# A change to a kernel

A Trainium2 kernel in raw Bass. Each change is traced through the code before it is run; then its result is given, and at the end why.

## The inputs

From the reference program:

~~~python
D_MODEL = 1024
BATCH = 1
SEQ = 1024
DEPTH = 1
DEC_BATCH = 8
DEC_SEQ = 16
PAST_LEN = 512
CHUNK = 64
HEAD_DIM = 64
A_HEADS = 8
A_KV_HEADS = 2
A_GROUP = A_HEADS // A_KV_HEADS
WINDOW = 128
WINDOW_CHUNKS = WINDOW // CHUNK
B_HEADS = 4
B_VDIM = 2 * HEAD_DIM
N_MEM = 256
X_HEADS = 4
X_HEAD_DIM = D_MODEL // X_HEADS
D_FF = 4 * D_MODEL
ROPE_THETA = 10000.0
EPS = 1e-6
Q_BLOCK = 128
A_Q = A_HEADS * HEAD_DIM
A_KV = A_KV_HEADS * HEAD_DIM
B_QK = B_HEADS * 2 * HEAD_DIM
B_V = B_HEADS * B_VDIM
D_IN = A_Q + 2 * A_KV + 2 * B_QK + B_V
D_MIX = A_Q + B_V
kernel_name = "hybrid_swa_sink_diffattn_stream_step"
_drawn_inputs = setup_inputs
def setup_inputs(seed: int = 0) -> dict:
    key = jax.random.key(seed)
    ks = jax.random.split(key, 32)
    f32 = jnp.float32
    nrm = lambda k, shape, scale: jax.random.normal(k, shape, f32) * scale
    gain = lambda k, shape: 1.0 + 0.02 * jax.random.normal(k, shape, f32)
    return {
        "x_prompt": nrm(ks[0], (BATCH, SEQ, D_MODEL), 1.0),
        "x_sample": nrm(ks[1], (DEC_BATCH, DEC_SEQ, D_MODEL), 1.0),
        "cache_swa_k": nrm(ks[2], (DEPTH, DEC_BATCH, WINDOW, A_KV_HEADS, HEAD_DIM), 1.0),
        "cache_swa_v": nrm(ks[3], (DEPTH, DEC_BATCH, WINDOW, A_KV_HEADS, HEAD_DIM), 1.0),
        "cache_diff_k": nrm(ks[4], (DEPTH, DEC_BATCH, PAST_LEN, B_HEADS, 2, HEAD_DIM), 1.0),
        "cache_diff_v": nrm(ks[5], (DEPTH, DEC_BATCH, PAST_LEN, B_HEADS, B_VDIM), 1.0),
        "cache_mem_k": nrm(ks[6], (DEPTH, DEC_BATCH, N_MEM, X_HEADS, X_HEAD_DIM), 1.0),
        "cache_mem_v": nrm(ks[7], (DEPTH, DEC_BATCH, N_MEM, X_HEADS, X_HEAD_DIM), 1.0),
        "mem_prompt": nrm(ks[8], (BATCH, N_MEM, D_MODEL), 1.0),
        "g_attn": gain(ks[9], (DEPTH, D_MODEL)),
        "w_in": nrm(ks[10], (DEPTH, D_MODEL, D_IN), D_MODEL ** -0.5),
        "a_sinks": nrm(ks[11], (DEPTH, A_HEADS), 1.0),
        "lam_q1": nrm(ks[12], (DEPTH, HEAD_DIM), 0.1),
        "lam_k1": nrm(ks[13], (DEPTH, HEAD_DIM), 0.1),
        "lam_q2": nrm(ks[14], (DEPTH, HEAD_DIM), 0.1),
        "lam_k2": nrm(ks[15], (DEPTH, HEAD_DIM), 0.1),
        "g_subln": gain(ks[16], (DEPTH, B_VDIM)),
        "w_out": nrm(ks[17], (DEPTH, D_MIX, D_MODEL), D_MIX ** -0.5),
        "g_mem": gain(ks[18], (DEPTH, D_MODEL)),
        "w_xkv": nrm(ks[19], (DEPTH, D_MODEL, 2 * D_MODEL), D_MODEL ** -0.5),
        "g_cross": gain(ks[20], (DEPTH, D_MODEL)),
        "w_xq": nrm(ks[21], (DEPTH, D_MODEL, D_MODEL), D_MODEL ** -0.5),
        "w_xo": nrm(ks[22], (DEPTH, D_MODEL, D_MODEL), D_MODEL ** -0.5),
        "g_mlp": gain(ks[23], (DEPTH, D_MODEL)),
        "w_up": nrm(ks[24], (DEPTH, D_MODEL, D_FF), D_MODEL ** -0.5),
        "w_down": nrm(ks[25], (DEPTH, D_FF, D_MODEL), D_FF ** -0.5),
        "g_final": gain(ks[26], (D_MODEL,)),
    }
def setup_inputs(seed=0):
    import zlib
    import numpy as np
    out = dict(_drawn_inputs(seed))
    spreads = {}
    factors = {'g_attn': 2.848,
     'a_sinks': 8.0,
     'lam_q2': 8.0,
     'g_subln': 5.172,
     'g_mem': 2.902,
     'g_cross': 8.0,
     'g_mlp': 3.461,
     'g_final': 2.788}
    for name, (base, spread) in spreads.items():
        noise = np.random.default_rng([zlib.crc32(name.encode()), seed]).standard_normal(out[name].shape)
        drawn = base * np.exp(spread * noise) if base else spread * noise
        out[name] = __import__('jax').numpy.asarray(drawn.astype(out[name].dtype))
    for name, factor in factors.items():
        out[name] = (out[name] * factor).astype(out[name].dtype)
    return out
~~~

## The kernel

This version passes the check below. Parts that the changes do not touch are left out, as marked.

~~~python
from contextlib import ExitStack
import concourse.bass as bass
from concourse import mybir
F32 = mybir.dt.float32
F32R = mybir.dt.float32r
ALU = mybir.AluOpType
ACT = mybir.ActivationFunctionType
AX = mybir.AxisListType
P = 128
D = 1024
KD = D // P
SEQ, DECB, DECS = 1024, 8, 16
PT = SEQ // P
TT = PT + 1
TOK = TT * P
# ... lines 16 to 19 left out
UC = 256
UE = KD * UC
DFF = 4 * D
GF = 2
NG = DFF // (GF * P)
# ... lines 25 to 44 left out
I_X = I_D2 + len(HEADS_2)
# ... lines 46 to 135 left out
def build(nc, a, o):
    ctx = ExitStack()
    with ctx:
# ... lines 139 to 155 left out
        def sem(name):
            return ctx.enter_context(nc.semaphore(name))
# ... lines 158 to 177 left out
        rstd = sb("rstd", [P, 40])
# ... lines 179 to 228 left out
        (qx_stage,), (p_x, pt_x, zx, oc), (sq, hid_lo, hs_lo, h8_hi, h8_lo) = region(
            [("qx_stage", [P, 4, CH], F32)],
            [("p_x", [P, 2, 512], F32), ("pt_x", [P, 2, 512], F32), ("zx", [P, KD, DECB, 32], F32),
             ("oc", [P, 2, 256], F32)],
            [("sq", [P, GF, TOK], F32), ("hid_lo", [P, 2, 4 * P], F32R), ("hs_lo", [P, 3, 2, P], F32R),
             ("h8_hi", [P, GF, P], F32R), ("h8_lo", [P, GF, P], F32R)])
# ... lines 235 to 265 left out
        banks = ctx.enter_context(nc.psum_tensor("banks", [P, 8 * 512], F32))
        ps = [banks[:, 512 * i:512 * i + 512] for i in range(8)]
# ... lines 268 to 281 left out
        s_gain = sem("s_gain")
        s_sq = sem("s_sq")
        s_var = sem("s_var")
        s_rstd = sem("s_rstd")
# ... lines 286 to 353 left out
        s_relu = sem("s_relu")
        s_square = sem("s_square")
# ... lines 356 to 361 left out
        s_hhi = sem("s_hhi")
        s_hlo = sem("s_hlo")
        s_pv = sem("s_pv")
        s_pa = sem("s_pa")
# ... lines 366 to 372 stand in the diff
        U_IN, U_KV, U_OUT, U_XQ, U_XO, U_MLP = 0, 9, 17, 21, 25, 29
        units = ([cols(a["w_in"][0], c) for c in UNIT_ORDER] + [cols(a["w_xkv"][0], c) for c in range(8)]
                 + [cols(a[w][0], c) for w in ("w_out", "w_xq", "w_xo") for c in range(4)])
        assert len(units) == U_MLP
        Q_IN, Q_XQ = 0, Q_OUT + 4 * TT
        Q_XO = Q_XQ + 24
        Q_END = Q_XO + 4 * TT
# ... lines 380 to 385 stand in the diff
            return u % 2
        def wview(buf, u):
            return buf[:, wslot(u), :].rearrange("p (k n) -> p k n", k=KD)
# ... lines 389 to 412 left out
        def bank_of(q):
            if Q_BESIDE <= q < Q_OUT:
                return ps[beside_bank(q)][:, 0:UC]
            return ps[q % 4][:, 0:UC]
        def roped_turn(q):
            u, t = divmod(q - Q_IN, TT)
            return 8 * (u - 1) + t if u in (1, 2) and t < PT else None
        def roped_out(n):
            return ps[4 + n % 4][:, 0:2 * P].rearrange("p (h t) -> p h t", h=2)
        def roped_sets(n):
            slot = 2 if n < PT else 0
            cs = slice((n % PT) * P, (n % PT + 1) * P)
# ... lines 425 to 440 left out
        def stores(q):
# ... lines 442 to 445 left out
            if q >= Q_KV:
                c, t = divmod(q - Q_KV, MT)
                dst = mem_k if c < 4 else mem_v
                return [(dst[t * P:(t + 1) * P, (c % 4) * UC:(c % 4 + 1) * UC], slice(0, UC))]
# ... lines 450 to 467 left out
            dst = p_dst[rows] if t < PT else s_dst
# ... lines 469 to 499 left out
        def scores_before(i, j):
            first = I_X if i >= I_X else 0
            return max((H_AT[m] + k + 1 for m in range(first, i) for k in range(HALVES[STEPS[m][0]])
# ... lines 503 to 509 left out
        def prepared_on(i, j):
            on = [n for n, (m, _, b) in enumerate(PREP_LIST) if I_D2 <= m < i < I_X and b in score_banks(i, j)]
# ... lines 512 to 533 left out
        def out_bank(i):
            if i >= I_X:
                return ps[6 + i % 2]
            return ps[6][:, 0:256]
        def sample_columns(xt, pair):
            return xt[:, :, SEQ + 32 * pair:SEQ + 32 * pair + 32].rearrange("p (h b) t -> p b h t", b=2)
        def turned_back(i):
            return out_bank(i)[:, 0:256].rearrange("p (b h t) -> p b h t", b=2, h=4)
        PHASES = ((None, 0, I_X), (-2, I_X, I_END))
        U_VEC, U_ACT, U_SS, U_HID = 19, 12, 12, 7
# ... lines 544 to 549 stand in the diff
            view = buf.rearrange("p f (q r t) -> p f q r t", q=2, r=2)
            return {"a11": view[:, 0, :, 0, :], "s3": view[:, 0, :, 1, :], "a12": view[:, 1, :, 0, :],
                    "a22": view[:, 1, :, 1, :], "s1": tail[:, 0], "s2": tail[:, 1], "s4": tail[:, 2]}
        end_hi, end_lo = (x[:, 0, 0:1024].rearrange("p (f n) -> p f n", f=2) for x in (xt_hi, xt_lo))
        end_s_hi, end_s_lo = (x[:, 1, 0:768].rearrange("p (m q t) -> p m q t", m=3, q=2) for x in (xt_hi, xt_lo))
        HID = (hid_at(hid_hi, hs_hi), hid_at(hid_lo, hs_lo))
        HID_END = (hid_at(end_hi, end_s_hi), hid_at(end_lo, end_s_lo))
        DOWN = tuple({"b11": d[:, 0, :], "t2": d[:, 1, :], "b21": d[:, 2, :], "b22": d[:, 3, :],
                      "t1": e[:, 0, :], "t3": e[:, 1, :], "t4": e[:, 2, :]}
# ... lines 559 to 561 left out
        def _(sp):
# ... lines 563 to 571 left out
            def load_gain(name):
                g = a[name] if name == "g_final" else a[name][0]
                sp.dma_start(gain[:, :], g.partition_broadcast(P)).then_inc(s_gain, 16)
            def x_tile(t):
                return x_prompt[t * P:(t + 1) * P, :] if t < PT else x_sample
            def load_constants():
                sp.dma_start(pick[:, :], a["c_pick"]).then_inc(s_const, 16)
                sp.dma_start(side[:, :], a["c_side"]).then_inc(s_const, 16)
                for n, name in enumerate(("lam_q1", "lam_k1", "lam_q2", "lam_k2")):
# ... lines 581 to 623 left out
            def load_head_queries_keys(hd):
# ... lines 625 to 629 left out
                for dst, src in ((head_q, q_diff_d[0:SEQ, cs]), (head_k, dk_p[:, cs])):
                    sp.dma_start(dst, src.rearrange("(t p) n -> p t n", p=P)).then_inc(s_head_in[hd % 2], 16)
# ... lines 632 to 638 left out
            sp.wait_ge(s_av, PT)
# ... lines 640 to 728 left out
            sp.wait_ge(s_xs, norm_no(F_N3))
# ... lines 730 to 785 left out
            with sp.Fori(0, NG - 2) as i:
                sp.wait_ge(s_uplo, i * 2 + 2)
                load_up(i + 2)
                sp.wait_ge(s_downlo, i * 2 + 3)
# ... lines 790 to 799 stand in the diff
        def _(pool):
            pool.memset(mhalf[:, :], -0.5).then_inc(s_mhalf, 1)
            pool.wait_ge(s_mhalf, 1)
            def rsqrt(f):
                n = norm_no(f)
                pool.wait_ge(s_sq, n + 1)
                pool.tensor_scalar(rstd[:, n:n + 1], sumsq[:, n:n + 1], 1.0 / D, EPS, ALU.mult, ALU.add).then_inc(s_var, 1)
                pool.wait_ge(s_var, n + 1)
                pool.tensor_tensor(rstd[:, n:n + 1], rstd[:, n:n + 1], mhalf[:, 0:1], ALU.pow).then_inc(s_rstd, 1)
            def store(q):
                pool.wait_ge(s_evac, q + 1)
                src = stage if q < Q_XQ else qx_stage
                for dst, part in stores(q):
                    staged = src[:, q % 4, part]
                    if len(dst.shape) == 3 and dst.shape[0] == P:
                        staged = staged.rearrange("p (g d) -> p g d", d=HD)
                    pool.dma_start(dst, staged).then_inc(s_store[q % 4], 16)
            for t in range(TT):
                rsqrt(F_N1 + t)
# ... lines 819 to 822 left out
            for dst, src in ((sk_s, "cache_swa_k"), (sv_s, "cache_swa_v")):
                old = a[src].rearrange("l b s h d -> (l b) s (h d)")
                pool.dma_start(dst[:, 0:P - DECS, :], old[:, DECS:P, :]).then_inc(s_cache, 16)
            def rsqrt_mem():
                cs = slice(mem_no(0), mem_no(MT))
                pool.wait_ge(s_msq, MT)
                pool.tensor_scalar(rstd[:, cs], sumsq[:, cs], 1.0 / D, EPS, ALU.mult, ALU.add).then_inc(s_mvar, 1)
                pool.wait_ge(s_mvar, 1)
                pool.tensor_tensor(rstd[:, cs], rstd[:, cs], mhalf[:, 0:MT], ALU.pow).then_inc(s_mrstd, 1)
            def head_scale(i):
# ... lines 833 to 835 left out
                pool.tensor_scalar(ovar[:, k, 0:1], osum[:, k, 0:1], 1.0 / P, EPS, ALU.mult, ALU.add).then_inc(s_ovar, 1)
# ... lines 837 to 839 left out
                pool.tensor_tensor(oscale[:, k:k + 1], orstd[:, k, 0:1], rden[:, k, 0:1], ALU.mult).then_inc(s_oscale, 1)
            def store_heads(i):
                kind, x, y = STEPS[i]
                k = slot_of(i)
                if kind == "swa":
                    pool.wait_ge(s_out, i + 1)
                    dst = mix_d[x * P:(x + 1) * P, 0:512].rearrange("p (v j d) -> p v j d", v=2, j=2)[:, :, y, :]
                    pool.dma_start(dst, ostage[:, k, :].rearrange("p (v d) -> p v d", v=2)).then_inc(s_ostore[k], 16)
                    return
                pool.wait_ge(s_ofin, DIFF_NO[i] + 1)
                dst = mix_d[y * P:(y + 1) * P, 512 + x * P:512 + (x + 1) * P]
                pool.dma_start(dst, ostage[:, k, 0:dst.shape[1]]).then_inc(s_ostore[k], 16)
# ... lines 852 to 867 left out
            pool.tensor_scalar(ovar8[:, :], osum8[:, :], 1.0 / P, EPS, ALU.mult, ALU.add).then_inc(s_mix8v, 1)
# ... lines 869 to 873 left out
            for hd in range(4):
                dst = mix_d[SEQ:TOK, 512 + hd * P:512 + (hd + 1) * P].rearrange("(h b q) d -> h q b d", h=2, q=DECS)
                for n in range(2):
                    pool.dma_start(dst[n], o8_rows[n][32 * hd:32 * hd + DECS]).then_inc(s_mix8d, 16)
            for t in range(TT):
                rsqrt(F_N2 + t)
            for q in range(Q_XQ, Q_XO):
                store(q)
            for t in range(TT):
                rsqrt(F_N3 + t)
            def add_copied(g, n, t):
                pool.wait_ge(s_copied, g * U_ACT + (n + 1))
                dst = h[:, t, 0:512]
                pool.tensor_tensor(dst, dst, added[:, n % 2, :], ALU.add).then_inc(s_padd, 1)
            def add_phase(g, phase):
                t = 4 * phase
                for n, tile in enumerate((t, t + 2, t, t + 1, t + 2, t + 3)):
                    if n >= 2:
                        pool.wait_ge(s_padd, g * U_ACT + (6 * phase + n))
                    add_copied(g, 6 * phase + n, tile)
# ... lines 894 to 905 stand in the diff
        @block.scalar
        def _(act):
            def copy(out, in_, **kw):
                return nc.scalar.activation(out, in_, ACT.Copy, **kw)
            def split_hi(u):
# ... lines 911 to 913 left out
                copy(w_hi[:, wslot(u), :], w_raw[:, u % 2, :]).then_inc(s_whi, 1)
            def square(f):
                n = norm_no(f)
                if f < F_MIX:
                    act.wait_ge(s_x[f % 4], 16 * (f // 4 + 1))
                if f >= 2:
                    act.wait_ge(s_tr, 2 * min(f - 1, F_FIN))
                if f >= F_FIN + 2:
                    act.wait_ge(s_sq, n - 1)
                nc.scalar.activation(scaled[:, f % 2, :], feed_source(f), ACT.Square,
                                     accum_out=sumsq[:, n:n + 1]).then_inc(s_sq, 1)
            def turned_hi(f, tok):
                for j in range(2):
                    n = 2 * f + j
                    act.wait_ge(s_tr, n + 1)
                    copy(xt_hi[:, 4 * j:4 * j + 4, tok:tok + P],
                         ps[4 + (n + 2) % 4].rearrange("p (k t) -> p k t", k=4)).then_inc(s_xhi, 1)
# ... lines 931 to 934 left out
            def roped_hi(q):
                n = roped_turn(q)
                if n is not None:
                    act.wait_ge(s_rt, n + 1)
                    copy(roped_sets(n)[0], roped_out(n), scale=1.0 if n < PT else HD ** -0.5).then_inc(s_rthi, 1)
# ... lines 940 to 942 left out
            def first_hi(c):
                act.wait_ge(s_raw_part[c] if c < 3 else s_raw[0], 16)
                cs = slice(512 * c, 512 * c + 512)
                copy(w_hi[:, 0, cs], w_raw[:, 0, cs]).then_inc(s_whi_part if c < 3 else s_whi, 1)
            def second_hi(c):
                act.wait_ge(s_raw[1], 16)
                cs = slice(512 * c, 512 * c + 512)
                copy(w_hi[:, 1, cs], w_raw[:, 1, cs]).then_inc(s_whi_part if c < 3 else s_whi, 1)
            def split_hi_parts(u, parts):
# ... lines 952 to 954 left out
                for c in parts:
# ... lines 956 to 959 left out
                    copy(w_hi[:, wslot(u), cs], w_raw[:, u % 2, cs]).then_inc(s_whi if c == 3 else s_whp, 1)
# ... lines 961 to 991 left out
            def prep_out(n):
# ... lines 993 to 1009 left out
                elif what == "mem":
                    t, j = divmod(k, 2)
                    copy(xm_hi[:, 4 * j:4 * j + 4, t * P:(t + 1) * P], blocks).then_inc(s_memhi, 1)
                    return
                elif what == "head":
                    hd, g = divmod(k, 4)
                    dst = (q_hi if g < 2 else k_hi)[hd]
# ... lines 1017 to 1038 left out
            def turned_out(i):
                kind, x, y = STEPS[i]
                dst = turned[:, i % 2, :] if i < I_X else pt_x[:, i % 2, :]
# ... lines 1042 to 1080 left out
            def out_act(i):
# ... lines 1082 to 1090 left out
                if kind == "crosss":
                    act.wait_ge(s_oct, x + 1)
                    copy(sample_columns(xt_hi, x), turned_back(i)).then_inc(s_ohi, 1)
# ... lines 1094 to 1158 left out
            def up_half_hi(g, half):
# ... lines 1160 to 1163 left out
                copy(w_hi[:, 1, cs], w_raw[:, 1, cs]).then_inc(s_uphi, 1)
            def down_unit_hi(g):
# ... lines 1166 to 1168 left out
                else:
                    act.wait_ge(s_pv, g * U_VEC)
                copy(down_hi, down_raw).then_inc(s_downhi, 1)
                act.wait_ge(s_tdown, g * 3 + 3)
                copy(w3_hi[:, 0:2, :], t_odd)
                copy(w3_hi[:, 2, :], t_four).then_inc(s_downhi, 1)
            def relu(g, c):
                act.wait_ge(s_up, g * 3 + (c + 1))
                src = banks[:, 1024 * (c % 2):1024 * (c % 2) + 1024].rearrange("p (b n) -> p b n", b=2)
                nc.scalar.activation(sq[:, :, c * CH:(c + 1) * CH], src[:, :, 0:CH], ACT.Relu).then_inc(s_relu, 1)
            def squared(g, c):
                act.wait_ge(s_relu, g * 3 + (c + 1))
                cs = slice(c * CH, (c + 1) * CH)
                nc.scalar.activation(sq[:, :, cs], sq[:, :, cs], ACT.Square).then_inc(s_square, 1)
            def hidden_free(g, n):
                if not (isinstance(g, int) and g == 0):
                    act.wait_ge(s_hlo, g * U_HID + (n - U_HID))
            def pair_hi(g, q):
                act.wait_ge(s_mix_hid, g * U_SS + (4 * q + 2))
                cs = slice(2 * P * q, 2 * P * q + 2 * P)
                copy(hid_hi[:, :, cs], sq[:, :, cs]).then_inc(s_hhi, 1)
                act.wait_ge(s_mix_hid, g * U_SS + (4 * q + 4))
                copy(hs_hi[:, :, q, :], s_tmp[:, :, q, :]).then_inc(s_hhi, 1)
            def batch_hi(g, last):
                act.wait_ge(s_mix_hid, g * U_SS + 10)
                copy(end_hi if last else hid_hi, sq[:, :, 4 * P:8 * P]).then_inc(s_hhi, 1)
                act.wait_ge(s_mix_hid, g * U_SS + 12)
                copy(end_s_hi if last else hs_hi, s_tmp).then_inc(s_hhi, 1)
            def single_hi(g):
                if not (isinstance(g, int) and g == 0):
                    act.wait_ge(s_pv, g * U_VEC)
                copy(h8_hi, sq[:, :, SEQ:TOK]).then_inc(s_hhi, 1)
            def product_out(g, n):
                act.wait_ge(s_pa, g * U_ACT + (n + 1))
                if not (isinstance(g, int) and g == 0 and n < 2):
# ... lines 1204 to 1218 stand in the diff
                    act.wait_ge(s_tr, 2 * (F_N3 + TT))
                else:
                    act.wait_ge(s_pa, g * U_ACT)
                pair_hi(g, 0)
                hidden_free(g, 6)
                relu(g, 1)
                squared(g, 1)
                pair_hi(g, 1)
            def group(g):
                up_half_hi(g + 1, 0)
                product_out(g, 0)
                product_out(g, 1)
# ... lines 1231 to 1233 left out
                squared(g, 2)
                for n in range(2, 6):
                    product_out(g, n)
                batch_hi(g, False)
                single_hi(g)
                hidden_free(g + 1, 4)
                relu(g + 1, 0)
                product_out(g, 6)
                product_out(g, 7)
                squared(g + 1, 0)
                for n in range(8, 12):
                    product_out(g, n)
# ... lines 1246 to 1248 left out
            copy(w_hi[:, 1, :], w_raw[:, 1, :]).then_inc(s_whi, 1)
            norm_beside(F_N3, Q_END)
            relu(0, 0)
            squared(0, 0)
            hidden_ahead(0)
            group(0)
            with act.Fori(0, NG - 2) as i:
                group(i + 1)
# ... lines 1257 to 1274 stand in the diff
            V = nc.vector
            rows_done = [0]
            def row(op):
# ... lines 1278 to 1284 left out
            def scale(f, gains):
                n = norm_no(f)
                dve.wait_ge(s_rstd, n + 1)
                dve.wait_ge(s_gain, 16 * gains)
                V.scalar_tensor_tensor(scaled[:, f % 2, :], feed_source(f), rstd[:, n:n + 1], gain[:, :],
                                       ALU.mult, ALU.mult).then_inc(s_xs, 1)
            def turned_lo(f, tok):
                for j in range(2):
                    n = 2 * f + j
                    dve.wait_ge(s_xhi, n + 1)
                    V.tensor_tensor(xt_lo[:, 4 * j:4 * j + 4, tok:tok + P],
                                    ps[4 + (n + 2) % 4].rearrange("p (k t) -> p k t", k=4),
# ... lines 1297 to 1313 left out
            def finish_projection(q):
                bank = bank_of(q)
# ... lines 1316 to 1322 left out
                if not n:
                    V.tensor_copy(stage[:, q % 4, :], bank[:, 0:UC]).then_inc(s_evac, 1)
                    return
                hh = n // HD
                x = bank[:, 0:n].rearrange("p (h s j) -> p h s j", h=hh, s=2)
# ... lines 1328 to 1332 left out
                V.tensor_tensor(ra.rearrange("p (h s j) -> p h s j", h=hh, s=2), x, cos, ALU.mult).then_inc(s_rope, 1)
                V.tensor_tensor(rb.rearrange("p (h s j) -> p h s j", h=hh, s=2), x[:, :, ::-1, :], sin,
                                ALU.mult).then_inc(s_rope, 1)
                if n < UC:
                    V.tensor_copy(stage[:, q % 4, n:UC], bank[:, n:UC]).then_inc(s_rope, 1)
                rope_steps[0] += 2 + (n < UC)
                dve.wait_ge(s_rope, rope_steps[0])
                V.tensor_tensor(stage[:, q % 4, 0:n], ra, rb, ALU.add).then_inc(s_evac, 1)
            def add_residual(q, first):
                c, t = divmod(q - first, TT)
                dst = h[:, t, c * UC:(c + 1) * UC]
                dve.wait_ge(s_gemm, q + 1)
                V.tensor_tensor(dst, dst, ps[q % 4][:, 0:UC], ALU.add).then_inc(s_evac, 1)
            def stage_cross_queries(q):
# ... lines 1347 to 1349 left out
                V.tensor_scalar(qx_stage[:, q % 4, :], ps[q % 4][:, 0:CH], NMEM ** -0.5, None, ALU.mult).then_inc(s_evac, 1)
# ... lines 1351 to 1382 left out
            for n in range(2):
                V.tensor_tensor_reduce(lam_p[:, n, :], lam_in[:, 2 * n, :], lam_in[:, 2 * n + 1, :], 1.0, 0.0,
                                       ALU.mult, ALU.add, lam_s[:, n:n + 1]).then_inc(s_lam, 1)
# ... lines 1386 to 1414 left out
            def scale_mem():
                dve.wait_ge(s_mrstd, 1)
                dve.wait_ge(s_gmem, 16)
                for m in range(MT):
                    n = mem_no(m)
                    V.scalar_tensor_tensor(memsc[:, m, :], memx[:, m, :], rstd[:, n:n + 1], gain_mem,
                                           ALU.mult, ALU.mult).then_inc(s_mxs, 1)
# ... lines 1422 to 1446 left out
            def combine(i):
# ... lines 1448 to 1457 left out
                if kind == "swas":
                    p = prob_parts(i, 0)
                    V.tensor_scalar(p, p, rden[:, k, 0:1], None, ALU.mult).then_inc(s_comb, 1)
                elif kind == "diff":
# ... lines 1462 to 1464 left out
                    V.scalar_tensor_tensor(p0, p1, ratio[:, k, :], p0, ALU.mult, ALU.add).then_inc(s_comb, 1)
                elif kind == "diffs":
                    dve.wait_ge(s_pt, G_AT[i - 1])
                    V.tensor_scalar(pick_c[:, i % 2, :], pick[:, :], rden[:, k, 0:1], lam_row[:, 0:1],
                                    ALU.mult, ALU.mult).then_inc(s_comb, 1)
                else:
                    p = prob_parts(i, 0)
                    V.tensor_tensor(p, p, rden[:, k, 0:n].unsqueeze(2).to_broadcast([P, n, NMEM]),
                                    ALU.mult).then_inc(s_comb, 1)
            def out_dve(i):
                kind, x, y = STEPS[i]
                bank = out_bank(i)
# ... lines 1477 to 1518 left out
            def own_stream(i):
                x = STEPS[i][1]
                o, bank = oc[:, x % 2, :], out_bank(i)
                dve.wait_ge(s_av, i + 1)
                row(V.tensor_scalar(o, bank[:, 0:256], side[:, 0:1], None, ALU.mult))
                V.scalar_tensor_tensor(o, bank[:, 256:512], side[:, 1:2], o, ALU.mult, ALU.add).then_inc(s_oc, 1)
            def head_low(n):
# ... lines 1526 to 1530 left out
                if g < 2:
                    V.scalar_tensor_tensor(q_lo[hd][:, cs], src, HD ** -0.5, q_hi[hd][:, cs].bitcast(F32),
                                           ALU.mult, ALU.subtract).then_inc(s_preplo, 1)
# ... lines 1534 to 1645 left out
            def mixed(g, n, first, count, sums):
                view = sq[:, :, first * P:(first + 2 * count) * P].rearrange("p f (q r t) -> p f q r t", q=count, r=2)
                a11, a21, a12, a22 = (view[:, f, :, r, :] for f in range(2) for r in range(2))
                s1, s2, s4 = (sums[:, m] for m in range(3))
                V.tensor_tensor(s1, a21, a22, ALU.add).then_inc(s_mix_hid, 1)
# ... lines 1651 to 1655 left out
            def pair_mixed(g, q):
                dve.wait_ge(s_square, g * 3 + (q + 1))
                mixed(g, 4 * q, 2 * q, 1, s_tmp[:, :, q:q + 1, :])
            def pair_lo(g, q):
                cs = slice(2 * P * q, 2 * P * q + 2 * P)
                dve.wait_ge(s_hhi, g * U_HID + (2 * q + 1))
                V.tensor_tensor(hid_lo[:, :, cs], sq[:, :, cs], hid_hi[:, :, cs].bitcast(F32), ALU.subtract)\
                    .then_inc(s_hlo, 1)
                dve.wait_ge(s_hhi, g * U_HID + (2 * q + 2))
                V.tensor_tensor(hs_lo[:, :, q, :], s_tmp[:, :, q, :], hs_hi[:, :, q, :].bitcast(F32), ALU.subtract)\
                    .then_inc(s_hlo, 1)
            def batch_mixed(g):
                dve.wait_ge(s_square, g * 3 + 3)
                dve.wait_ge(s_hlo, g * U_HID + 4)
# ... lines 1670 to 1699 stand in the diff
                                       ALU.mult, ALU.mult).then_inc(s_y, 1)
            def hidden_ahead(g):
                pair_mixed(g, 0)
                down_unit_lo(g)
# ... lines 1704 to 1706 left out
            def group(g):
                up_half_lo(g + 1, 0)
                add_some(g, 0, 0, 8)
# ... lines 1710 to 1713 left out
                single_lo(g)
                down_even(g + 1)
                add_some(g, 1, 0, 8)
                add_single(g)
                hidden_ahead(g + 1)
            scale(F_N3 + TT - 1, 3)
# ... lines 1720 to 1722 left out
            down_even(0)
            dve.wait_ge(s_tr, 2 * (F_N3 + TT))
            hidden_ahead(0)
            group(0)
# ... lines 1727 to 1742 stand in the diff
            mm = nc.tensor.matmul
            tr = nc.tensor.transpose
            def turn(f):
# ... lines 1746 to 1750 left out
                else:
                    pe.wait_ge(s_xs, norm_no(f) + 1)
                for j in range(2):
# ... lines 1754 to 1756 left out
                    for k in range(4):
                        blk = 4 * j + k
                        last = tr(ps[4 + (n + 2) % 4][:, k * P:(k + 1) * P], scaled[:, f % 2, blk * P:(blk + 1) * P],
                                  ident[:, :])
                    last.then_inc(s_tr, 1)
            def project(q, u, x_hi_t, x_lo_t, tok, blocks=range(KD)):
# ... lines 1763 to 1766 left out
                for k in blocks:
                    for n, (xt, w) in enumerate(((x_hi_t, hi), (x_hi_t, lo), (x_lo_t, hi))):
# ... lines 1769 to 1898 left out
            def scores(i):
# ... lines 1900 to 1904 left out
                if kind == "swas":
                    pe.wait_ge(*prepared(PREP_NO[("q_swa", PT)]))
                if kind == "swa" and y == 0:
                    pe.wait_ge(*prepared(PREP_NO[("q_swa", x)]))
                if kind == "diff" and x == 0:
                    pe.wait_ge(s_rtlo, PT + y + 1)
# ... lines 1911 to 1921 left out
                if kind == "swa":
                    first = max(x - 1, 0)
# ... lines 1924 to 1992 left out
            def turn_probs(i):
                kind, x, y = STEPS[i]
                pe.wait_ge(s_comb, i + 1)
                if i == 0:
                    pe.wait_ge(s_rtlo, 2 * PT)
# ... lines 1998 to 2090 left out
            def attention(before, first, end):
                for what, _ in PREP.get(before, ()):
                    prep(PREP_NO[what])
                for i in range(first, end + 2):
# ... lines 2095 to 2098 left out
                    if first <= i - 3 < end and STEPS[i - 3][0] == "crosss":
# ... lines 2100 to 2105 left out
                    elif len(beside) > 1:
                        project_beside(beside[0])
                    if first <= i - 2 < end:
# ... lines 2109 to 2114 left out
                    elif len(beside) == 1:
# ... lines 2116 to 2119 left out
                    if first <= i - 1 < end:
# ... lines 2121 to 2126 left out
            for c in range(4):
                pe.wait_ge(s_wlo, U_XQ + c + 1)
                for r in range(6):
# ... lines 2130 to 2134 left out
                    features(ps[q % 4][:, 0:CH], wview(w_hi, U_XQ + c)[:, :, b * P:(b + 1) * P],
# ... lines 2136 to 2142 left out
            def up(g, c, halves=None):
                for b in range(GF):
                    out = ps[2 * (c % 2) + b][:, 0:CH]
                    for k in range(KD):
# ... lines 2147 to 2149 left out
                        for n, (w, xt) in enumerate(((up_hi, xt_hi), (up_hi, xt_lo), (up_lo, xt_hi))):
                            last = mm(out, w[:, k, cols_], xt[:, k, c * CH:(c + 1) * CH],
                                      start=(k == 0 and n == 0), stop=(k == KD - 1 and n == 2))
                    if b == 0 and c == 1 and not (isinstance(g, int) and g == 0):
                        pe.wait_ge(s_hadd, g * U_VEC - 1)
                last.then_inc(s_up, 1)
            def product(bank, x, w, at, begin, hid, done):
                for n, (m, r) in enumerate(((0, 0), (0, 1), (1, 0))):
                    left = hid[m][x] if at is None else hid[m][x][:, at, :]
# ... lines 2159 to 2168 stand in the diff
                if not begun:
                    if phase == 0:
                        pe.wait_ge(s_hadd, vec)
                    pe.wait_ge(s_copied, act_ + (c - 2))
                product(4, "a11", "b11", 0, True, hid, s_pa)
                if not begun:
                    pe.wait_ge(s_copied, act_ + c)
                product(5, "a11", "b11", 1, True, hid, s_pa)
                product(6, "s1", "t1", 0, True, hid, s_pv)
                pe.wait_ge(s_copied, act_ + (c + 1))
                product(4, "s2", "t2", 0, False, hid, s_pv)
                product(7, "s1", "t1", 1, True, hid, s_pv)
                pe.wait_ge(s_copied, act_ + (c + 2))
                product(5, "s2", "t2", 1, False, hid, s_pv)
                pe.wait_ge(s_hadd, vec + (d + 1))
                product(6, "s4", "b22", 0, False, hid, s_pv)
                pe.wait_ge(s_hadd, vec + (d + 2))
                product(4, "s3", "t3", 0, False, hid, s_pv)
                pe.wait_ge(s_hadd, vec + (d + 3))
                product(7, "s4", "b22", 1, False, hid, s_pv)
                pe.wait_ge(s_hadd, vec + (d + 4))
                product(5, "s3", "t3", 1, False, hid, s_pv)
                if single:
                    pe.wait_ge(s_hlo, g * U_HID + 7)
                    pe.wait_ge(s_relu, g * 3 + 2)
                    product(3, 0, "b11", None, True, SINGLE, s_pv)
                pe.wait_ge(s_hadd, vec + (d + 5))
                product(6, "a12", "b21", 0, True, hid, s_pa)
                pe.wait_ge(s_hadd, vec + (d + 6))
                product(4, "a22", "t4", 0, False, hid, s_pa)
                pe.wait_ge(s_hadd, vec + (d + 7))
                product(7, "a12", "b21", 1, True, hid, s_pa)
                pe.wait_ge(s_hadd, vec + (d + 8))
                product(5, "a22", "t4", 1, False, hid, s_pa)
                if single:
                    pe.wait_ge(s_hadd, vec + 17)
                    product(3, 0, "t1", None, False, SINGLE, None)
                    product(3, 1, "b22", None, False, SINGLE, s_pv)
                    pe.wait_ge(s_copied, act_ + 10)
# ... lines 2208 to 2217 stand in the diff
                up(g + 1, 2)
            pe.wait_ge(s_evac, Q_END)
            pe.wait_ge(s_wlo, U_MLP + 1)
            pe.wait_ge(s_xt, 2 * (F_N3 + 6))
# ... lines 2222 to 2225 left out
            pe.wait_ge(s_xt, 2 * (F_N3 + TT))
            pe.wait_ge(s_relu, 1)
            up(0, 2)
# ... lines 2229 to 2236 stand in the diff
_OUTS = [('y_prompt', (1, SEQ, D)), ('y_sample', (DECB, DECS, D)),
         ('swa_k_prompt', (1, 1, P, 2, HD)), ('swa_v_prompt', (1, 1, P, 2, HD)),
         ('diff_k_prompt', (1, 1, SEQ, 4, 2, HD)), ('diff_v_prompt', (1, 1, SEQ, 4, 2 * HD)),
         ('mem_k_prompt', (1, 1, NMEM, 4, 256)), ('mem_v_prompt', (1, 1, NMEM, 4, 256)),
# ... lines 2241 to 2251 left out
    head, which, query = np.arange(P) // 32, np.arange(P) // 16 % 2, np.arange(P) % 16
# ... lines 2253 to 2272 left out
~~~

## The check

Each version is built for the chip and then run in the instruction-level simulator with its race detector on. The run must end, and the outputs must be finite and agree with the reference within bounds. A version can fail by a data race, a semaphore race, a deadlock, NaN or inf, wrong values, a read of memory that it has not written, or a refusal by the build. The simulator fills memory that was never written with NaN and refuses most reads of bytes that still belong to an earlier tile.

## Change 1, to the kernel above

~~~diff
--- before.py
+++ after.py
@@ -366,7 +366,10 @@
         s_hadd = sem("s_hadd")
         s_copied = sem("s_copied")
         s_padd = sem("s_padd")
+        s_hlast = sem("s_hlast")
         s_y = sem("s_y")
+        s_ys = sem("s_ys")
+        s_yp = sem("s_yp")
         s_yd = [sem("s_yd0"), sem("s_yd1")]
         def cols(w, c):
             return w.rearrange("(k p) n -> p k n", p=P)[:, :, c * UC:(c + 1) * UC]
@@ -380,6 +383,8 @@
         F_N1, F_MIX, F_N2, F_N3, F_FIN = 0, 9, 18, 27, 36
         def norm_no(f):
             return f if f < F_MIX else f - TT
+        def final_no(t):
+            return norm_no(F_FIN + FINAL_ORDER.index(t))
         def mem_no(m):
             return 4 * TT + m
         def wslot(u):
@@ -544,6 +549,8 @@
         up_hi, up_lo = (w[:, 1, :].rearrange("p (k n) -> p k n", k=KD) for w in (w_hi, w_lo))
         down_raw = w_raw[:, 0, :].rearrange("p (m n) -> p m n", m=4)
         down_hi, down_lo = (w[:, 0, :].rearrange("p (m n) -> p m n", m=4) for w in (w_hi, w_lo))
+        FINAL_ORDER = (0, 8, 1, 2, 3, 4, 5, 6, 7)
+        BY_POOL = (8, 1, 2)
         square_out = w_raw[:, 1, :].rearrange("p (s n) -> p s n", s=2)
         gain_final = w_raw[:, 0, 0:D]
         def hid_at(buf, tail):
@@ -790,10 +797,13 @@
                 load_down(i + 2)
             sp.wait_ge(s_downlo, 2 * NG - 1)
             sp.dma_start(gain_final, a["g_final"].partition_broadcast(P)).then_inc(s_gain, 16)
-            for t in range(TT):
-                sp.wait_ge(s_y, t + 1)
+            for n, t in enumerate((0, 8, 3, 1, 4, 5, 2, 6, 7)):
+                if t in BY_POOL:
+                    sp.wait_ge(s_yp, BY_POOL.index(t) + 1)
+                else:
+                    sp.wait_ge(s_y, (0, 3, 4, 5, 6, 7).index(t) + 1)
                 dst = y_prompt[t * P:(t + 1) * P, :] if t < PT else y_sample
-                sp.dma_start(dst, h[:, t, :]).then_inc(s_yd[t % 2], 16)
+                sp.dma_start(dst, h[:, t, :]).then_inc(s_yd[n % 2], 16)
             sp.wait_ge(s_yd[0], 16 * 5)
             sp.wait_ge(s_yd[1], 16 * 4)
         @block.gpsimd
@@ -894,12 +904,27 @@
             with pool.Fori(0, NG - 1) as i:
                 add_phase(i, 0)
                 add_phase(i, 1)
-            add_phase(NG - 1, 0)
-            for t in range(4):
-                rsqrt(F_FIN + t)
-            add_phase(NG - 1, 1)
-            for t in range(4, TT):
-                rsqrt(F_FIN + t)
+            def final_gain(t):
+                pool.wait_ge(s_ys, BY_POOL.index(t) + 1)
+                pool.wait_ge(s_gain, 16 * 4)
+                pool.tensor_tensor(h[:, t, :], h[:, t, :], gain_final, ALU.mult).then_inc(s_yp, 1)
+            end = NG - 1
+            add_phase(end, 0)
+            rsqrt(F_FIN)
+            for n, tile in ((6, 4), (7, 6)):
+                pool.wait_ge(s_padd, end * U_ACT + n)
+                add_copied(end, n, tile)
+            rsqrt(F_FIN + 1)
+            rsqrt(F_FIN + 2)
+            final_gain(8)
+            rsqrt(F_FIN + 3)
+            final_gain(1)
+            rsqrt(F_FIN + 4)
+            rsqrt(F_FIN + 5)
+            rsqrt(F_FIN + 6)
+            rsqrt(F_FIN + 7)
+            rsqrt(F_FIN + 8)
+            final_gain(2)
             pool.wait_ge(s_cache, 32)
             for i in range(4):
                 pool.wait_ge(s_store[i], store_count[i])
@@ -1204,15 +1229,21 @@
                     act.wait_ge(s_padd, g * U_ACT + (n - 1))
                 copy(added[:, n % 2, :], ps[(4, 5, 6, 4, 7, 5)[n % 6]]).then_inc(s_copied, 1)
             def final_square(t):
-                vec = (5, 6, 7, 8, 13, 14, 15, 16, 19)[t]
+                vec = (5, 6, 7, 8, 16, 17, 18, 19, 11)[t]
                 act.wait_ge(s_hadd, (NG - 1) * U_VEC + vec)
-                if t < PT:
-                    act.wait_ge(s_padd, (NG - 1) * U_ACT + (3, 4, 5, 6, 9, 10, 11, 12)[t])
-                n = norm_no(F_FIN + t)
-                if t >= 2:
+                if t < 4:
+                    act.wait_ge(s_padd, (NG - 1) * U_ACT + (3, 4, 5, 6)[t])
+                elif t < PT:
+                    act.wait_ge(s_hlast, t - 3)
+                n = final_no(t)
+                if n >= norm_no(F_FIN) + 2:
                     act.wait_ge(s_sq, n - 1)
-                nc.scalar.activation(square_out[:, t % 2, :], h[:, t, :], ACT.Square,
+                nc.scalar.activation(square_out[:, n % 2, :], h[:, t, :], ACT.Square,
                                      accum_out=sumsq[:, n:n + 1]).then_inc(s_sq, 1)
+            def final_by_act(t):
+                n = final_no(t)
+                act.wait_ge(s_rstd, n + 1)
+                copy(h[:, t, :], h[:, t, :], scale=rstd[:, n:n + 1]).then_inc(s_ys, 1)
             def hidden_ahead(g):
                 down_unit_hi(g)
                 if isinstance(g, int) and g == 0:
@@ -1257,18 +1288,23 @@
             end = NG - 1
             hidden_free(end, 7)
             relu(end, 2)
-            squared(end, 2)
             product_out(end, 0)
             product_out(end, 1)
+            squared(end, 2)
+            act.wait_ge(s_square, end * 3 + 3)
+            single_hi(end)
             batch_hi(end, True)
-            single_hi(end)
-            for n in range(2, 8):
+            for n in range(2, 6):
                 product_out(end, n)
-            for t in range(4):
+            final_square(0)
+            product_out(end, 6)
+            product_out(end, 7)
+            for t in FINAL_ORDER[1:4]:
                 final_square(t)
-            for n in range(8, 12):
-                product_out(end, n)
-            for t in range(4, TT):
+            for n, t in enumerate(BY_POOL):
+                final_by_act(t)
+                final_square(n + 3)
+            for t in (6, 7):
                 final_square(t)
         @block.vector
         def _(dve):
@@ -1670,30 +1706,41 @@
                 mixed(g, 8, 4, 2, s_tmp)
             def batch_lo(g, last):
                 hi, lo, hs, ls = (end_hi, end_lo, end_s_hi, end_s_lo) if last else (hid_hi, hid_lo, hs_hi, hs_lo)
-                dve.wait_ge(s_hhi, g * U_HID + 5)
+                dve.wait_ge(s_hhi, g * U_HID + (5 + last))
                 V.tensor_tensor(lo, sq[:, :, 4 * P:8 * P], hi.bitcast(F32), ALU.subtract).then_inc(s_hlo, 1)
-                dve.wait_ge(s_hhi, g * U_HID + 6)
+                dve.wait_ge(s_hhi, g * U_HID + (6 + last))
                 V.tensor_tensor(ls, s_tmp, hs.bitcast(F32), ALU.subtract).then_inc(s_hlo, 1)
-            def single_lo(g):
-                dve.wait_ge(s_hhi, g * U_HID + 7)
+            def single_lo(g, last=False):
+                dve.wait_ge(s_hhi, g * U_HID + (5 if last else 7))
                 V.tensor_tensor(h8_lo, sq[:, :, SEQ:TOK], h8_hi.bitcast(F32), ALU.subtract).then_inc(s_hlo, 1)
             def add_product(g, n, t, half, bank):
                 dst = h[:, t, 512 * half:512 * half + 512]
                 dve.wait_ge(s_pv, g * U_VEC + (n + 1))
                 V.tensor_tensor(dst, dst, ps[bank], ALU.add).then_inc(s_hadd, 1)
-            def add_some(g, phase, first, end):
+            def add_some(g, phase, first, end, base=8):
                 t = 4 * phase
                 for n in range(first, end):
                     if n >= 4:
-                        dve.wait_ge(s_hadd, g * U_VEC + (8 * phase + (2, 1, 4, 3)[n - 4]))
-                    add_product(g, 8 * phase + n, t + (1, 0, 3, 2, 0, 1, 2, 3)[n], 1, (6, 4, 7, 5, 6, 4, 7, 5)[n])
+                        dve.wait_ge(s_hadd, g * U_VEC + (base * phase + (2, 1, 4, 3)[n - 4]))
+                    add_product(g, base * phase + n, t + (1, 0, 3, 2, 0, 1, 2, 3)[n], 1, (6, 4, 7, 5, 6, 4, 7, 5)[n])
             def add_single(g):
                 add_product(g, 16, PT, 0, 3)
                 add_product(g, 17, PT, 1, 3)
                 dve.wait_ge(s_hadd, g * U_VEC + 17)
                 add_product(g, 18, PT, 0, 4)
+            def add_single_last(g):
+                add_product(g, 8, PT, 0, 3)
+                dve.wait_ge(s_hadd, g * U_VEC + 9)
+                add_product(g, 9, PT, 0, 2)
+                add_product(g, 10, PT, 1, 3)
+            def add_last(g):
+                for n, (t, bank) in enumerate(((4, 6), (5, 4), (6, 7), (7, 5))):
+                    dst = h[:, t, 0:512]
+                    dve.wait_ge(s_pa, g * U_ACT + (9 + n))
+                    dve.wait_ge(s_padd, g * U_ACT + 8)
+                    V.tensor_tensor(dst, dst, ps[bank], ALU.add).then_inc(s_hlast, 1)
             def final_scale(t):
-                n = norm_no(F_FIN + t)
+                n = final_no(t)
                 dve.wait_ge(s_rstd, n + 1)
                 dve.wait_ge(s_gain, 16 * 4)
                 V.scalar_tensor_tensor(h[:, t, :], h[:, t, :], rstd[:, n:n + 1], gain_final,
@@ -1727,16 +1774,16 @@
             with dve.Fori(0, NG - 2) as i:
                 group(i + 1)
             end = NG - 1
+            add_some(end, 0, 0, 4)
             batch_mixed(end)
-            add_some(end, 0, 0, 4)
+            add_some(end, 0, 4, 8)
+            single_lo(end, True)
             batch_lo(end, True)
-            single_lo(end)
-            add_some(end, 0, 4, 8)
-            add_some(end, 1, 0, 4)
+            add_single_last(end)
             final_scale(0)
-            add_some(end, 1, 4, 8)
-            add_single(end)
-            for t in range(1, TT):
+            add_some(end, 1, 0, 8, 11)
+            add_last(end)
+            for t in (3, 4, 5, 6, 7):
                 final_scale(t)
         @block.tensor
         def _(pe):
@@ -2159,10 +2206,10 @@
                     last = mm(ps[bank], left, DOWN[r][w], start=(begin and n == 0), stop=True, skip_group_check=True)
                 if done is not None:
                     last.then_inc(done, 1)
-            def pairs(g, phase, hid, single):
+            def pairs(g, phase, hid, single, d, lows):
                 vec, act_ = g * U_VEC, g * U_ACT
-                d, c = 8 * phase, 6 * phase
-                pe.wait_ge(s_hlo, g * U_HID + (4 + 2 * phase))
+                c = 6 * phase
+                pe.wait_ge(s_hlo, g * U_HID + lows)
                 if phase == 0:
                     pe.wait_ge(s_downlo, g * 2 + 2)
                 begun = isinstance(g, int) and g == 0 and phase == 0
@@ -2208,10 +2255,10 @@
                     product(4, 1, "b21", None, True, SINGLE, s_pv)
             SINGLE = tuple({f: x[:, f, :] for f in range(GF)} for x in (h8_hi, h8_lo))
             def group(g):
-                pairs(g, 0, HID, False)
+                pairs(g, 0, HID, False, 0, 4)
                 pe.wait_ge(s_relu, g * 3 + 3)
                 up(g + 1, 0, -1)
-                pairs(g, 1, HID, True)
+                pairs(g, 1, HID, True, 8, 6)
                 pe.wait_ge(s_relu, g * 3 + 2)
                 up(g + 1, 1)
                 pe.wait_ge(s_relu, g * 3 + 4)
@@ -2229,8 +2276,16 @@
             group(0)
             with pe.Fori(0, NG - 2) as i:
                 group(i + 1)
-            pairs(NG - 1, 0, HID, False)
-            pairs(NG - 1, 1, HID_END, True)
+            end = NG - 1
+            pairs(end, 0, HID, False, 0, 4)
+            pe.wait_ge(s_hlo, end * U_HID + 5)
+            pe.wait_ge(s_relu, end * 3 + 2)
+            product(3, 0, "b11", None, True, SINGLE, s_pv)
+            product(2, 1, "b21", None, True, SINGLE, s_pv)
+            pe.wait_ge(s_hadd, end * U_VEC + 9)
+            product(3, 0, "t1", None, False, SINGLE, None)
+            product(3, 1, "b22", None, False, SINGLE, s_pv)
+            pairs(end, 1, HID_END, False, 11, 7)
 _INS = ['x_prompt', 'x_sample', 'cache_swa_k', 'cache_swa_v', 'cache_diff_k', 'cache_diff_v', 'cache_mem_k',
         'cache_mem_v', 'mem_prompt', 'g_attn', 'w_in', 'a_sinks', 'lam_q1', 'lam_k1', 'lam_q2', 'lam_k2', 'g_subln',
         'w_out', 'g_mem', 'w_xkv', 'g_cross', 'w_xq', 'w_xo', 'g_mlp', 'w_up', 'w_down', 'g_final']
~~~

### Trace

1. The hunks in order.
- Semaphores: `s_hlast`, `s_ys`, `s_yp` are new.
- Helpers: `final_no(t)` maps a tile to its norm column through `FINAL_ORDER = (0, 8, 1, ..., 7)`; `BY_POOL = (8, 1, 2)`.
- SP: output stores go in the order 0, 8, 3, 1, 4, 5, 2, 6, 7 on `s_yp` or `s_y`, alternating `s_yd[n % 2]`.
- Pool: the last group adds only copied products 0 to 7, and runs nine `rsqrt` with three `final_gain`, the first `rsqrt` standing between products 5 and 6.
- ACT: new waits in `final_square`, new `final_by_act`, `single_hi` before `batch_hi`, and products 8 to 11 not copied.
- DVE: `add_single_last` (banks 3, 2, 3), `add_last` (banks 6, 4, 7, 5), base 11 for the second phase, and final scaling of 0, 3, 4, 5, 6, 7.
- PE: `pairs` takes `d` and `lows`; tile 8's products stand between the phases, on banks 3 and 2.

2. Low and high counts in the last group, relative to `end * U_HID`. The pairs give `s_hhi` 1 to 4. `single_hi` gives 5 and `batch_hi` gives 6 and 7. `single_lo(end, True)` waits for 5 and `batch_lo` for `5 + last` = 6 and `6 + last` = 7. For `last=False` the sums are 5 and 6, as before. `s_hlo` becomes 5 at the single and 6, 7 at the batch. PE waits for 5 before tile 8 and `lows` = 7 before phase 1, so each reader follows its own data. The ordinary groups pass 4 and 6, which equals `4 + 2 * phase`.

3. Does `single_hi` read `sq` too early, now that no mix wait precedes it? `squared(end, 2)` writes columns 768 to 1151, and `act.wait_ge(s_square, end * 3 + 3)` stands before the copy. Its overwrite of `h8_hi` waits for `s_pv` at `g * U_VEC`, which covers the previous group's tile 8 products. `batch_hi` writes over `xt_hi`; `relu(end, 2)` waited for `s_up` at `end * 3 + 3`, so the last `up` has finished reading.

4. PE vector products, relative to `end * 19`. Phase 0 gives `s_pv` 1 to 8. Tile 8 gives 9 (bank 3), 10 (bank 2), 11 (bank 3). Phase 1 gives 12 to 19. DVE `add_single_last` waits for 9, 10, 11 with banks 3, 2, 3. `add_some(end, 1, 0, 8, 11)` waits for 12 to 19. The increments of `s_hadd` are 1 to 8, 9 to 11, 12 to 19; the total stays 19.

5. Is the arithmetic for tile 8 kept? Half 0 was b11 from bank 3 plus b21 from bank 4; b21 now comes from bank 2. Half 1 continues bank 3 with t1 and b22 with `begin` False. `pe.wait_ge(s_hadd, end * U_VEC + 9)` stands before those, so the b11 partial has been read. The PSUM page allows a synchronised read of a partial sum. The b21 start clears bits in bank 2 only, so bank 3's bits survive.

6. Who else uses banks 2 and 3? `relu(end, 1)` reads columns 1024 to 2047, those two banks. PE waits for `s_relu` at `end * 3 + 2`. `relu(end, 2)` reads banks 0 and 1. No `up` follows. DVE reads bank 2 only after `s_pv` 10, and nothing writes it later.

7. Phase 1 bank reuse with `d = 11`, `c = 6`. `product(4, ...)` waits for copied 4, whose source was bank 4; `product(5, ...)` for 6, bank 5. Copied 7 and 8 (banks 4 and 5) come from `product_out(end, 6)` and `(end, 7)`, both still issued. The later waits on `s_hadd` are 12 to 19, matching the first eight adds of this phase: bank 6 is read at 12 and 16, bank 4 at 13 and 17, bank 7 at 14 and 18, bank 5 at 15 and 19. The removed copies 8 to 11 had a waiter at `act_ + 10`, but it is under `single`, now False.

8. `add_last`: n = 0 waits for `s_pa` 9, bank 6, tile 4; then 10 with 4, 11 with 7, 12 with 5. The old table at n % 6 = 2 to 5 gives banks 6, 4, 7, 5 and tiles t to t+3, so these agree. Can Pool still be changing the left halves? Pool adds products 6 and 7 to tiles 4 and 6, reaching `s_padd` 8, and `dve.wait_ge(s_padd, g * U_ACT + 8)` orders both before DVE.

9. `final_square` waits. Tiles 0 to 3: `s_hadd` 5 to 8, `s_padd` 3 to 6. Tiles 4 to 7: adds n = 4 to 7 give 16 to 19, and `s_hlast` 1 to 4. Tile 8: 11, after both halves. `square_out` slots: numbers 27 and 28 take slots 1 and 0; number 29 waits for `s_sq` 28, which frees slot 1. The scratch is `w_raw[:, 1, :]`, last read by the up split. The first square waits for the last group's adds, which follow DVE's `up_half_lo(end, ...)` in program order; ACT's own split is earlier too, behind products already copied.

10. Could the queues form a cycle? ACT copies 0 and 1, squares chunk 2, then `batch_hi` needs `s_mix_hid` 10 and 12. DVE's `add_some(end, 0, 0, 4)` needs only `s_pv` 1 to 4, which need copies 1 and 2, so `batch_mixed` is reached. ACT then copies 2 to 5 while DVE does adds 5 to 8. PE gets `s_hlo` 5, and tile 8 proceeds.
DVE stops at `final_scale(0)`: it needs `s_rstd` 28, from Pool's `rsqrt(F_FIN)` after six adds, from `final_square(0)`, which waits for `s_hadd` 5 and `s_padd` 3. None needs a later DVE action. The gain load waits on `s_downlo` only, at `2 * NG - 1`.

11. Closing hand-offs. ACT squares 8, 1, 2 (`s_sq` 29 to 31), then scales 8 after `s_rstd` 29, squares 3, scales 1 after 30, squares 4, scales 2 after 31, squares 5, 6, 7. Pool makes 29 and 30 before waiting for `s_ys` 1, and 31 before `s_ys` 2. Squaring 4 needs `s_hlast` 1, from DVE after `final_scale(0)` and after `s_padd` 8, which Pool made before `rsqrt(F_FIN + 1)`. Then Pool's remaining five waits, `s_sq` 32 to 36, are met, although `final_by_act(2)` stands between squares 4 and 5: it needs only 31. No cycle appears.

12. Are the in-place writes of `h` ordered? For tile 8, ACT scales after the rstd that depends on its own square. Pool waits for `s_ys`, and SP for `s_yp`. Tiles 1 and 2 follow the same chain. DVE scales tile 4 after `s_rstd` 33, hence after both the square and `s_hlast` 1. `s_y` counts 0, 3, 4, 5, 6, 7, which is SP's tuple. Even n gives five stores and odd n four, matching 16 * 5 and 16 * 4.

13. Operands. Pool's multiply uses three SBUF operands, so no PSUM is touched. ACT's Copy takes a [P,1] scale from SBUF; the Trainium skill's ScalarE activation tables page says scale may be a per-partition pointer. `gain_final` is read by Pool behind `s_gain` 64. Three more semaphores are added; the full count lies in lines left out.

14. Weighing. Every count agrees and no ring of waits was found. The riskiest new access is PE's continuation of bank 3 while DVE drains tile 8, closed by `pe.wait_ge(s_hadd, end * U_VEC + 9)`; next is DVE's add to the left halves, closed by the wait for `s_padd` 8. The remaining doubt is the unseen semaphore total and builder rules. The forecast is a pass.

Verdict before the run: it passes the check (chance of passing: 88 in 100).

### Result

The version passed the check. It also gave the right result on a Trainium2 chip.

## Why change 1 passed

A near version failed with a data race:

~~~text
RaceCondition: Single-core race (core 0)
READ(sq) without proper synchronization with prior op WRITE(sq) which is Activation instruction #1209, but this READ is only synchronized with Activation instructions through #1206.
Prior Instruction I-2993 : ACT Activation wait:S[s_relu]>=48 out=[dt.float32@sq_set+768:[[2304, 128], [1152, 2], [1, 384]]] in=[dt.float32@sq_set+768:[[2304, 128], [1152, 2], [1, 384]], 0, 1, 0] func=ActivationFunctionType.Square  update:S[s_square]++1
[cut]
~~~

From that version to this one:

~~~diff
--- before.py
+++ after.py
@@ -1292,4 +1292,5 @@
             product_out(end, 1)
             squared(end, 2)
+            act.wait_ge(s_square, end * 3 + 3)
             single_hi(end)
             batch_hi(end, True)
~~~

The riskiest place is the new order on ACT in the last group. `single_hi(end)` copies `sq[:, :, SEQ:TOK]`, columns 1024 to 1151, soon after `squared(end, 2)` writes columns 768 to 1151 in place. Before the change `batch_hi(end, True)` stood first. Its waits on `s_mix_hid` at 10 and 12 depend on DVE's `batch_mixed`, which waits for `s_square` at `g * 3 + 3`, so they covered the square. With `single_hi` moved ahead, only `act.wait_ge(s_square, end * 3 + 3)` does.

The near version lacks just that line. Its message names a read of `sq` against Activation instruction #1209, a Square waiting for `s_relu` at 48. With `end` = 15, 15 * 3 + 3 = 48; offset 768 and length 384 are the slice of `squared(end, 2)`. The reader is not named; it is likely the copy in `single_hi`.

The rule comes from the message: program order on ACT does not count as synchronisation. The VectorE page supports it, reporting stale same-engine reads without a semaphore, a ScalarE accumulator output used as the next `scale` among them.

Elsewhere the renumbered counts agree: `s_hadd` still totals 19, tile 8 owns 9 to 11, and the left halves wait for `s_padd` 8.

The trace in hindsight. The forecast was right. Step 3 decided it: it asked whether `single_hi` reads `sq` too early without the mix wait, and closed that with the `s_square` wait, the line the near version lacks. Step 14 ranked PE's continuation of bank 3 as the riskiest access; the near run shows the `sq` read was an equally narrow place. Step 13 left the semaphore total open because those lines are left out; the build and the simulator run settle it, and the separate chip run gave the right result. Recounted and agreeing: `s_hhi` 5 to 7, `s_pv` 9 to 11 and 12 to 19, `s_rstd` 28 to 31 and 33, `s_sq` 32 to 36, and five and four stores.

To carry over. When an instruction is moved ahead of another on the same engine, list the waits it inherited from that other one, and check that its own semaphore wait still covers the engine's last write of the bytes it reads.
